# A change to a kernel

A Trainium2 kernel in raw Bass. Each change is traced through the code before it is run; then its result is given, and at the end why.

## The inputs

From the reference program:

~~~python
D_MODEL = 1024
BATCH = 1
SEQ = 512
DEPTH = 2
N_A_LAYERS = DEPTH // 2
N_B_LAYERS = DEPTH - N_A_LAYERS
CONV_WIDTH = 31
N_HEADS = 16
HEAD_DIM = D_MODEL // N_HEADS
D_FF = 4 * D_MODEL
D_PLE = 256
Q_BLOCK = 128
EPS = 1e-6
NEG_BIG = -1e30
DEPTH_2 = 1
LRU_WIDTH = 512
LRU_HEADS = 8
LRU_HEAD_DIM = LRU_WIDTH // LRU_HEADS
LRU_CONV = 4
LRU_C = 8.0
MOBA_HEADS = 8
MOBA_HEAD_DIM = 64
MOBA_WIDTH = MOBA_HEADS * MOBA_HEAD_DIM
MOBA_BLOCK = 256
MOBA_TOPK = 3
MOBA_Q_CHUNK = 16
MEM_LEN = 256
XATTN_HEADS = 4
XATTN_HEAD_DIM = 128
XATTN_WIDTH = XATTN_HEADS * XATTN_HEAD_DIM
N_BRANCH = 3
IN_COLS = 2 * LRU_WIDTH + 3 * MOBA_WIDTH + XATTN_WIDTH + N_BRANCH * D_MODEL
D_FF_2 = 3 * D_MODEL
FFN_CONV = 3
NORM_EPS = 1e-6
_drawn_inputs = setup_inputs
def setup_inputs(seed=0):
    out = dict(first_inputs(seed))
    for name, value in second_inputs(seed + 1).items():
        if name != "x":
            out[name + "_2"] = value
    return out
def setup_inputs(seed=0):
    import zlib
    import numpy as np
    out = dict(_drawn_inputs(seed))
    spreads = {}
    factors = {'mix_norm': 2.74,
     'conv_b_pw1': 5.219,
     'conv_b_dw': 2.767,
     'conv_ln_b': 5.596,
     'kv_norm': 4.45,
     'ple_norm': 8.0,
     'mix_norm_gain_2': 3.655,
     'lru_b_a_2': 29.157,
     'lru_b_x_2': 8.0,
     'mem_norm_gain_2': 8.0,
     'ffn_norm_gain_2': 10.471,
     'ffn_conv_b_2': 29.439,
     'final_norm_gain_2': 22.872,
     'lru_conv_b_2': 3.156}
    for name, (base, spread) in spreads.items():
        noise = np.random.default_rng([zlib.crc32(name.encode()), seed]).standard_normal(out[name].shape)
        drawn = base * np.exp(spread * noise) if base else spread * noise
        out[name] = __import__('jax').numpy.asarray(drawn.astype(out[name].dtype))
    for name, factor in factors.items():
        out[name] = (out[name] * factor).astype(out[name].dtype)
    return out
~~~

## The kernel

This version passes the check below. Parts that the changes do not touch are left out, as marked.

~~~python
from contextlib import ExitStack
import concourse.bass as bass
from concourse import mybir
F32 = mybir.dt.float32
F32R = mybir.dt.float32r
BF16 = mybir.dt.bfloat16
ALU = mybir.AluOpType
ACT = mybir.ActivationFunctionType
AX = mybir.AxisListType
P = 128
S = 512
D = 1024
KB = D // P
QB = S // P
SLAB = 16 * P
PART = SLAB // 2
RING = 4
AHEAD = RING - 1
TAPS = 31
POOL_TAPS = (9, 7, 7, 5)
PE_TAPS = (0, 0, 0, 5)
POOL_LEAD, CONV_LEAD = (4, 0, 0, 0), (11, 0, 0, 0)
EPS = 1e-6
MEM = 256
# ... lines 25 to 31 stand in the diff
PARAM_BLOCKS = [
    ("mix0", 8), ("mix1", 8), ("b_a1", 8), ("b_g1", 8), ("w_dw", 8 * TAPS), ("b_dw", 8), ("ln_g", 8), ("ln_b", 8),
    ("b_pw2", 8), ("kv", 8), ("ffn0", 8), ("ffn1", 8), ("ple0", 8), ("ple1", 8), ("final1", 8),
    ("mix2", 8), ("lru_w", 16), ("lru_b", 4), ("lru_ba", 4), ("lru_bx", 4), ("lam", 4), ("memg", 8),
# ... lines 36 to 42 left out
class Pos:
    def __init__(self, const, step=0, i=0):
        self.const, self.step, self.i = const, step, i
    def at(self, d=0):
        return self.const + d + self.step * self.i
    def slot(self, ring, d=0):
        return (self.const + d) % ring
    def turns(self, ring, d=0):
        assert self.step % ring == 0
        return (self.const + d) // ring + (self.step // ring) * self.i
    def plus(self, d):
        return Pos(self.const + d, self.step, self.i)
# ... lines 55 to 68 left out
def build(nc, hbm, out):
    led = Ledger()
    rows_of, freed_at, slab_at = [], [], []
    def phase(slabs=0, blks=0, rows=8, src=0, tiles=4, **more):
        at = {"slab": led.take("slab", slabs), "blk": led.take("blk", blks)}
# ... lines 74 to 76 left out
        for s, r in enumerate(of):
            b += 8 // r if r else tiles * (1 - s % 2)
# ... lines 79 to 90 left out
    memkv = phase(slabs=8, blks=8, rows=[8] * 4 + [0] * 4, src=8, tiles=2)
    ln = phase(split=8)
    pw2 = phase(slabs=8, src=12, blks=8, split=8, sq=8, acc=7, norm=1, stat=1)
# ... lines 94 to 100 left out
    gq = phase(slabs=8, blks=8, src=53)
# ... lines 102 to 125 left out
    with ExitStack() as ctx:
        def sb(name, shape, dt=F32, where=ctx):
            return where.enter_context(nc.sbuf_tensor(name, shape, dt))
        def sem(name):
            return ctx.enter_context(nc.semaphore(name))
# ... lines 131 to 140 left out
        inv_d = sb("inv_d", [P, P])
        ident, identb, tri = sb("ident", [P, P]), sb("identb", [P, P], BF16), sb("tri", [P, P], BF16)
        T = sb("T", [P, 4, S])
        U = sb("U", [P, 2, S])
        acc_sq, sqb = sb("acc_sq", [P, S]), sb("sqb", [P, 2, S])
# ... lines 146 to 149 left out
        rcol, colv = sb("rcol", [P, QB]), sb("colv", [P, QB])
        nmax, rsum, rinv = sb("nmax", [P, STATS]), sb("rsum", [P, STATS]), sb("rinv", [P, STATS])
        sp = sb("sp", [P, 8, 4])
        fin_gain, colv2 = sb("fin_gain", [P, KB]), sb("colv2", [P, QB])
        root, zeros = sb("root", [P, 2, QB]), sb("zeros", [P, QB])
# ... lines 155 to 160 left out
        with ExitStack() as lb:
            v_s, qT = sb("v_s", [P, QB, D], F32, lb), sb("qT", [P, KB, S], F32, lb)
# ... lines 163 to 169 left out
        with ExitStack() as lc:
# ... lines 171 to 178 left out
            with ExitStack() as c3:
                qm, vm = sb("qm", [P, 4, S], F32, c3), sb("vm", [P, QB, HALF], F32, c3)
# ... lines 181 to 184 left out
        km = mkv[:, :].rearrange("p (c s) -> p c s", c=4)
        big = u_pad[:, :, TAPS - 1:]
        bigs, proj_sb = (big, big1), kT
# ... lines 188 to 194 stand in the diff
        mem_sq = mkv[:, :].rearrange("p (k s) -> p k s", k=KB)
        SP_OPS = 9 + len(ATANH)
        conv_w, pool_w, prod_w = [], [], []
# ... lines 198 to 203 left out
        def pe_diag(s, n):
            return T[:, 2 * s, n * P:n * P + P] if n < 4 else U[:, 1, s * P:s * P + P]
        def conv_end(i, s=1):
            return conv_w[i].end + s + 1
        gp = ctx.enter_context(nc.psum_tensor("gp", [P, 4, S], F32))
        ms = ctx.enter_context(nc.psum_tensor("ms", [P, 4, S], F32))
# ... lines 210 to 228 left out
        m_hi, m_lo, p_hi_done, p_lo_done = sem("mem_hi"), sem("mem_lo"), sem("p_hi_done"), sem("p_lo_done")
        proj_stored, proj_back = [sem(f"proj_stored{i}") for i in range(2)], sem("proj_back")
        tap_done, pool_conv = sem("tap_product"), sem("pool_conv")
# ... lines 232 to 239 stand in the diff
        f_stat, f_v, f_exp, f_stored, f_chain = (
            sem("f_stat"), sem("f_v"), sem("f_exp"), sem("f_stored"), sem("f_chain"))
        wf_split, wf_hi_done, silu_done = sem("wf_split"), sem("wf_hi_done"), sem("silu_done")
# ... lines 243 to 248 left out
        c_eps, c_inv, root_done, diag_a, diag_v, row_done = (
# ... lines 250 to 252 left out
        diag_done, pe_tap_done = sem("tap_diagonal"), sem("pe_taps")
# ... lines 254 to 257 left out
        out_ready, stored = sem("out_ready"), sem("stored")
# ... lines 259 to 274 left out
        def _(q):
            def slab(pos, first):
                s = pos.slot(2)
                if not first:
                    q.wait_ge(w_lo_done, Pos(2 * pos.const, 2 * pos.step, pos.i).at(-2))
                at = Pos(slab_at[2 * pos.const], pos.step, pos.i).at()
                q.dma_start(raw[:, s], hbm["w"][at] if isinstance(at, int)
                            else hbm["w"][bass.ds(at, 1)].rearrange("a p n -> p (a n)")
                            ).then_inc(raw_ready[s], 16)
            def slabs(a, b):
                while a < 2:
                    slab(Pos(a), True)
                    a += 1
                while b > a:
                    n = 1
                    while a + n < b and slab_at[2 * (a + n)] == slab_at[2 * a] + n:
                        n += 1
                    if n % 2 or n < 4:
                        slab(Pos(a), False)
                        a += 1
                        continue
                    with q.Fori(0, n // 2) as i:
                        slab(Pos(a, 2, i), False)
                        slab(Pos(a + 1, 2, i), False)
                    a += n
# ... lines 300 to 313 left out
            q.dma_start(big, proj_hbm[0]).then_inc(proj_back, 16)
# ... lines 315 to 319 left out
            q.dma_start(negc_hbm, T[0:16, 3]).then_inc(f_stored, 16)
# ... lines 321 to 336 left out
            for t, name in ((wga, "w_a"), (wgx, "w_x")):
                q.wait_ge(wg_zero, 2)
                for hh in range(2):
                    q.dma_start(t[64 * hh:64 * hh + 64, :, 64 * hh:64 * hh + 64],
# ... lines 341 to 353 stand in the diff
            g.memset(identb[:], 0.0).then_inc(const_ready, 1)
            g.memset(tri[:], 0.0).then_inc(const_ready, 1)
            g.memset(inv_d[:], 1.0 / D).then_inc(const_ready, 1)
# ... lines 357 to 364 left out
            def slab(pos):
                src, at = part(pos)
                g.wait_ge(w_hi_done, pos.at(1))
                g.tensor_tensor(at(w_lo), src, f32(at(w_hi)), ALU.subtract).then_inc(w_lo_done, 1)
            def slabs(a, b):
                while a < b:
                    n = 1
                    while a + RING * n <= b and rows_of[a:a + RING] * n == rows_of[a:a + RING * n]:
                        n += 1
                    n -= 1
                    if n > 1:
                        with g.Fori(0, n) as i:
                            for s in range(RING):
                                slab(Pos(a + s, RING, i))
                        a += RING * n
                    else:
                        slab(Pos(a))
                        a += 1
            def add_taps(i, after):
                for n, (s, t) in enumerate(pool_w[i].steps):
                    g.wait_ge(tap_done, prod_w[i].at(s, t + 1))
                    if t >= 1:
                        g.wait_ge(pool_conv, pool_w[i].at(s, t - 1))
                    g.tensor_tensor(pool_sum[:, s], pool_sum[:, s], sqb[:, s], ALU.add).then_inc(pool_conv, 1)
                    for a in after.get(n, ()):
                        slab(Pos(a))
# ... lines 391 to 394 left out
                slab(Pos(s))
            add_taps(0, {0: [6], 3: [7], 6: [8], 9: [9], 12: [10], 15: [11]})
            p_low(0)
# ... lines 398 to 408 stand in the diff
            slabs(gq["slab"] + AHEAD, gxg["slab"] + AHEAD)
            g.wait_ge(lo_done, xat["split"] + 4)
            g.memset(wga[:], 0.0).then_inc(wg_zero, 1)
            g.memset(wgx[:], 0.0).then_inc(wg_zero, 1)
            g.memset(xap[:, :, 0:3], 0.0).then_inc(pad_zero, 1)
            slabs(gxg["slab"] + AHEAD, br[1]["slab"])
# ... lines 415 to 429 left out
            for a in range(AHEAD):
# ... lines 431 to 433 left out
            slabs(br[1]["slab"] + AHEAD, ffn2["slab"])
# ... lines 435 to 446 left out
        def _(pe):
# ... lines 448 to 456 left out
            def slab_ws(sp_, bp, x, k0=0, kk=8, n=S, ready=None, hook=None):
                s = sp_.slot(RING)
                cc = 8 // kk
                pe.wait_ge(w_lo_done, sp_.at(1))
                for c in range(cc):
                    b = free_bank(bp, c)
                    for k in range(kk):
                        if ready is not None and c == 0:
                            pe.wait_ge(lo_done, ready.at(k + 1))
                        at = (k * cc + c) * P
                        m = three(gp[:, b, 0:n], w_hi[:, s, at:at + P], w_lo[:, s, at:at + P],
                                  x[0][:, k0 + k, 0:n], x[1][:, k0 + k, 0:n], k == 0, k == kk - 1)
# ... lines 469 to 477 stand in the diff
                        xh, xl = x[0][:, k, t * P:t * P + P], x[1][:, k, t * P:t * P + P]
                        wh, wl = w_hi[:, s, at:at + 256], w_lo[:, s, at:at + 256]
                        m = three(gp[:, b, 0:256], xh, xl, wh, wl, k == 0, k == 7)
                    m.then_inc(blk_done, 1)
            def gemm(at, x, n_slabs=8, hook=None, ready=None):
                a = 0
                if hook or ready is not None:
# ... lines 485 to 495 left out
            def first_blocks(at, x, ready, n=2, hook=None, hook_k=8):
                sp_, bp = Pos(at["slab"]), Pos(at["blk"])
                banks = [free_bank(bp, c) for c in range(n)]
                for k in range(8):
# ... lines 500 to 502 left out
                    for c in range(n):
                        if k == 0:
                            pe.wait_ge(w_lo_done, sp_.at(c + 1))
                        s = sp_.slot(RING, c)
# ... lines 507 to 515 left out
            def stat(at, src_ready):
                pe.wait_ge(acc_done, src_ready)
                pe.matmul(ms[:, 0, :], inv_d[:], acc_sq[:], start=True, stop=True).then_inc(stat_done, 1)
            def col_stats():
                for t in range(QB):
                    m = pe.matmul(ms[:, 1, t:t + 1], acc_sq[:, t * P:t * P + P], inv_d[:, 0:1],
                                  start=True, stop=True, skip_group_check=True)
                m.then_inc(col_stat, 1)
            pe.wait_ge(const_ready, 8)
            def memory_stat():
                pe.wait_ge(msq_done, 1)
                pe.wait_ge(u_done, 1)
                for k in range(8):
                    m = pe.matmul(ms[:, 1, 0:MEM], inv_d[:], mem_sq[:, k], start=(k == 0), stop=(k == 7))
                m.then_inc(mstat_done, 1)
            def memory_turn():
                pe.wait_ge(mrstd_done, 1)
                pe.wait_ge(conv_done, conv_end(2, 0))
                for t in range(2):
                    m = pe.matmul(ms[:, 0, t:t + 1], U[:, 0, t * P:t * P + P], inv_d[:, 0:1], start=True, stop=True, skip_group_check=True)
# ... lines 536 to 542 left out
            def columns(src, at, start=True, stop=True):
                for t in range(QB):
                    m = pe.matmul(at[:, t:t + 1], src[:, t * P:t * P + P], inv_d[:, 0:1], start=start, stop=stop, skip_group_check=True)
                return m
            def clear_columns(at):
                pe.matmul(at[:, 0:QB], inv_d[:], zeros[:], start=True, stop=False, skip_group_check=True)
# ... lines 549 to 558 stand in the diff
            def pe_taps(s):
                pe.wait_ge(u_done, 7 + s)
                pe.wait_ge(diag_done, PE_TAPS[3] * (s + 1))
                for n in range(PE_TAPS[3]):
                    m = pe.matmul(ms[:, 1 + s, :], pe_diag(s, n), u_of(6 + s, TAPS - PE_TAPS[3] + n), start=(n == 0),
                                  stop=(n == PE_TAPS[3] - 1))
                m.then_inc(pe_tap_done, 1)
            first_blocks(pw1[0], A, x0["split"], hook=x_columns, hook_k=7)
            spread(0, x_diag, ms[:, 3])
            pair(0, 2)
            memory_stat()
            pair(1)
            pair(2)
# ... lines 572 to 579 stand in the diff
            pe.wait_ge(m_lo, 1)
            for s in range(4):
                slab_ws(Pos(memkv["slab"] + s), Pos(memkv["blk"] + s), M, n=MEM)
            def mean(k):
                pe.wait_ge(conv_done, conv_end(k // 2, k % 2))
                return pe.matmul(ms[:, 0, :], inv_d[:], big[:, k], start=(k == 0), stop=(k == 7), skip_group_check=True)
            pe.wait_ge(mcol_done, 1)
# ... lines 587 to 602 stand in the diff
                f = ffn[l]
                src = pw2 if l == 0 else wo
                gemm(f, X, ready=src["split"], hook=lambda: stat(f, src["acc"] + 7))
# ... lines 606 to 614 left out
            def kv_stats():
                stat(gq, gate[0]["acc"] + 7)
                col_stats()
            first_blocks(gq, B, gate[0]["split"], hook=kv_stats)
            rest_of(gq, B, 2, 8)
# ... lines 620 to 625 left out
            with pe.Fori(0, 2) as i:
                for s in range(2):
                    slab_xs(Pos(gv["slab"] + 2 * s, 4, i), Pos(gv["blk"] + 4 * s, 8, i), A, 4)
            def head_attention(at, n, queries, keys, values, before):
                t0, N = at["step"], 4 * n
                def S_(i):
                    j, qb = i // 4, ROW_TILE[i % 4]
                    w, bank = (qb + 1) * P, (ms, gp)[i % 2]
# ... lines 634 to 638 left out
                    for hh in range(2):
                        r = slice(64 * hh, 64 * hh + 64)
                        pe.matmul(bank[:, hh, 0:w], queries[r, j, qb * P:qb * P + P], keys[r, j, 0:w], start=True, stop=False)
                    for hh in range(2):
                        pe.matmul(bank[:, hh, qb * P:w], identb[:], tri[:], start=False, stop=True).then_inc(scored, 1)
# ... lines 644 to 652 left out
                def V_(i):
# ... lines 654 to 657 left out
                    for kb in range(qb + 1):
                        for hh in range(2):
                            c = j * P + 64 * hh
                            m = pe.matmul(gp[64 * hh:64 * hh + 64, 2 + j % 2, qb * P:qb * P + P], values[:, kb, c:c + 64],
                                          probT[(2 * i + hh) % 4][:, kb * P:kb * P + P], start=(kb == 0), stop=(kb == qb),
                                          skip_group_check=True)
# ... lines 664 to 674 left out
            def c_stats():
                pe.wait_ge(acc_done, gate[1]["acc"] + 7)
                columns(acc_sq, ms[:, 1])
                pe.wait_ge(fin_acc, 7)
                columns(acc_fin, ms[:, 1, QB:]).then_inc(col_stat, 1)
            first_blocks(gqx, A, fin["split"], n=3, hook=c_stats, hook_k=6)
            spread(2, fin_diag, ms[:, 0])
            rest_of(gqx, A, 3, 4)
            spread(3, var_diag, ms[:, 2])
            def memory_attention():
# ... lines 685 to 700 left out
                def V_(i):
# ... lines 702 to 707 left out
                    for kb in range(2):
                        m = pe.matmul(gp[:, 2 + j % 2, t * P:t * P + P], mv[:, kb, j * P:j * P + P],
                                      probT[i % 4][:, kb * P:kb * P + P], start=(kb == 0), stop=(kb == 1), skip_group_check=True)
# ... lines 711 to 751 left out
            for s in range(2):
                slab_xs(Pos(gvm["slab"] + 2 * s), Pos(gvm["blk"] + 4 * s), A, 4)
# ... lines 754 to 767 left out
            clear_columns(ms[:, 1])
            pe.wait_ge(acc_done, f["acc"] + 6)
            columns(acc_sq, ms[:, 1], False, False)
            pe.wait_ge(sq_done, f["sq"] + 8)
            columns(sqb[:, 1], ms[:, 1], False, True).then_inc(stat_x, 1)
            spread(4, end_diag, ms[:, 0])
            spread(4, end_diag, ms[:, 2])
        @block.scalar
        def _(act):
            def next_w(pos):
                if not pos.step and pos.const + AHEAD >= NS:
                    return
                src, at = part(pos, AHEAD)
                s = pos.slot(RING, AHEAD)
                act.wait_ge(raw_ready[s // 2], 16 * (pos.turns(RING, AHEAD) + 1))
                if pos.const > 0:
                    b = freed_at[pos.const - 1]
                    act.wait_ge(blk_done, Pos(b, freed_at[pos.const - 1 + pos.step] - b, pos.i).at())
                act.activation(at(w_hi), src, ACT.Copy).then_inc(w_hi_done, 1)
            def next_of(at, s):
                next_w(Pos(at["slab"] + s))
            def square(c, at):
                if c >= 3:
                    act.wait_ge(acc_done, at["acc"] + c - 2)
                dst = acc_sq[:] if c == 0 else sqb[:, c % 2]
                act.activation(dst, h[:, c], ACT.Square).then_inc(sq_done, 1)
# ... lines 794 to 816 left out
            def diagonal(n, diag):
                act.wait_ge(root_done, n + 1)
                for t in range(2, QB):
                    act.activation(diag[:, t * P:t * P + P], ident[:], ACT.Copy, scale=root[:, n % 2, t:t + 1]).then_inc(diag_a, 1)
# ... lines 821 to 825 left out
            diagonal(0, x_diag)
            next_w(Pos(0))
            def memory_squares():
                act.wait_ge(mem_ready, 16)
                act.activation(mem_sq, mem_raw[:], ACT.Square).then_inc(msq_done, 1)
# ... lines 831 to 835 left out
            def sigmoid(i, s):
                wait_evac(act, Pos(pw1[i]["blk"]), 2 * s + 1)
                act.activation(T[:, 2 * s + 1], T[:, 2 * s + 1], ACT.Sigmoid, bias=col("b_g1", 2 * i + s)).then_inc(sg_done, 1)
            def tap_products(i, after, hooks):
                for n, (s, t) in enumerate(prod_w[i].steps):
# ... lines 841 to 847 left out
                    else:
                        if t >= 2:
                            act.wait_ge(pool_conv, pool_w[i].at(s, t - 2))
                        m = act.activation(sqb[:, s], src, ACT.Copy, scale=col("w_dw", 8 * t + c))
                    m.then_inc(tap_done, 1)
                    for a in after.get(n, ()):
                        next_w(Pos(a - AHEAD))
# ... lines 855 to 867 left out
            def diagonals(s):
                act.wait_ge(row_done, 1)
# ... lines 870 to 875 left out
            def memory_high():
                act.wait_ge(mscaled, 8)
                act.activation(M[0], mem_raw[:], ACT.Copy).then_inc(m_hi, 1)
            def memory_root():
                act.wait_ge(mvar_done, 1)
                act.activation(U[:, 0, 0:MEM], var[:, 0:MEM], ACT.Sqrt).then_inc(mrstd_done, 1)
            def memory_values(s):
                bp = Pos(memkv["blk"] + 4 + 2 * s)
                if not s:
                    act.wait_ge(mcol_done, 1)
                for t in range(2):
                    wait_blk(act, bp, t)
                    act.activation(mv[:, t, 256 * s:256 * s + 256], gp[:, bp.slot(4, t), 0:256], ACT.Copy, scale=mcol[:, t:t + 1]
                                   ).then_inc(evac[bp.slot(4, t)], 1)
            sigmoid(0, 0)
            next_w(Pos(1))
            next_w(Pos(2))
# ... lines 893 to 900 left out
            next_w(Pos(17 - AHEAD))
            p_high(1)
            tap_products(2, {2: [18], 4: [19], 6: [20], 9: [21], 11: [22]},
                         {1: lambda: diagonals(0), 3: lambda: diagonals(1), 5: lambda: sigmoid(3, 0), 10: lambda: sigmoid(3, 1),
# ... lines 905 to 917 stand in the diff
            for k in range(8):
                act.wait_ge(normed, k + 1)
                if k >= 2:
                    act.wait_ge(lo_done, ln["split"] + k - 1)
# ... lines 922 to 934 stand in the diff
                next_w(pos)
                act.wait_ge(full, fu.at(k + 1))
                act.activation(H_[0][:, k], U[:, k % 2], ACT.Copy).then_inc(hi_done, 1)
            def last_norm_parts(c):
# ... lines 939 to 942 left out
                dst = acc_fin[:] if c == 0 else U[:, c % 2]
                act.activation(dst, h[:, c], ACT.Square, scale=col("final1", c)).then_inc(fin_sq, 1)
                act.activation(a_hi[:, c], h[:, c], ACT.Copy, scale=fin_gain[:, c:c + 1]).then_inc(hi_done, 1)
            def ffn_layer(l, X, H_):
                f = ffn[l]
                fu = f["full"]
                for k in range(8):
                    if k == 0:
                        finish_norm(pw2 if l == 0 else wo)
                    up_hi(Pos(f["slab"] + k), Pos(fu), H_, k)
                with act.Fori(0, 3) as i:
                    for s in range(8):
                        next_w(Pos(f["slab"] + 8 + s, 16, i))
                    for k in range(8):
                        up_hi(Pos(f["slab"] + 16 + k, 16, i), Pos(fu + 8, 8, i), H_, k)
                for k in range(8):
                    next_of(f, 56 + k)
                    prep(k, X, "ple%d" % l, f, lambda: wait_evac(act, Pos(f["blk"] + 56), k))
                g = gate[l]
                for c in range(9):
                    if c < 8:
                        next_of(g, c)
# ... lines 965 to 967 left out
                        act.activation(ms[:, 2 + c % 2], T[:, c % 2], ACT.Sigmoid).then_inc(sg_done, 1)
# ... lines 969 to 977 left out
            for s in range(8):
                next_of(gq, s)
# ... lines 980 to 988 left out
            for s in range(8):
                next_of(gk, s)
                if s == 0:
                    act.wait_ge(f_v, 2)
                    act.activation(T[0:16, 2], T[0:16, 1], ACT.Exp, scale=-1.0).then_inc(f_exp, 1)
            for s in range(4):
                next_of(gv, 2 * s)
                next_of(gv, 2 * s + 1)
# ... lines 997 to 1027 left out
            next_of(gqx, 0)
            act.wait_ge(col_var, 2)
            root_of(2, colv2[:], 2.0 ** 20)
            diagonal(2, fin_diag)
            act.activation(rcol[:], colv2[:], ACT.Sqrt).then_inc(col_done, 1)
            root_of(3, colv[:], 2.0 ** 20)
            diagonal(3, var_diag)
            for s in range(1, 4):
                next_of(gqx, s)
            def memory_attention():
# ... lines 1038 to 1052 left out
                for i in range(N + 3):
# ... lines 1054 to 1059 left out
                    if i in (9, 13):
                        next_of(gxg, i // 4 - 2)
                H_(3)
            memory_attention()
            def branch(n):
                at = br[n]
                for half in range(2):
                    bp = Pos(at["blk"] + 8 * half)
                    for s in range(6):
                        next_of(at, 6 * half + s)
                        if s < 4:
                            wait_evac(act, bp, s)
                            act.activation(T[:, s], T[:, s], ACT.Sigmoid).then_inc(sg_done, 1)
            for s in range(2, 8):
                next_of(gxg, s)
# ... lines 1075 to 1094 left out
            def gate_sigmoid(half, s):
                wait_evac(act, Pos(br[2]["blk"] + 8 * half), s)
                act.activation(T[:, s], T[:, s], ACT.Sigmoid).then_inc(sg_done, 1)
            for half in range(2):
                for s in range(2):
                    next_of(br[2], 6 * half + s)
# ... lines 1101 to 1128 left out
            def gu(sp_, gl, fu, k):
# ... lines 1130 to 1136 left out
                act.activation(T[:, k % 2], T[:, k % 2], ACT.Gelu_apprx_tanh, bias=bias).then_inc(gelu_done, 1)
                act.wait_ge(full, fu.at(k + 1))
                act.activation(a_hi[:, k], U[:, k % 2], ACT.Copy).then_inc(hi_done, 1)
            for k in range(8):
                gu(Pos(f["slab"] + 2 * k), Pos(0), Pos(f["full"]), k)
            with act.Fori(0, 2) as i:
                for s in range(8):
                    next_w(Pos(f["slab"] + 16 + s, 24, i))
                for k in range(8):
                    gu(Pos(f["slab"] + 24 + 2 * k, 24, i), Pos(24, 24, i), Pos(f["full"] + 8, 8, i), k)
            for k in range(8):
                next_of(f, 64 + k)
# ... lines 1149 to 1155 left out
            diagonal(4, end_diag)
            act.wait_ge(row_done, 6)
            act.activation(rstd[:], ms[:, 2], ACT.Copy).then_inc(rows_copied, 1)
        @block.vector
        def _(v):
            def tt(o, a, b, op):
                return v.tensor_tensor(o, a, b, op)
            def stt(o, a, s, b, op0, op1):
                return v.scalar_tensor_tensor(o, a, s, b, op0, op1)
            def low(at, n, o, full_ap, hi):
                v.wait_ge(hi_done, at + n + 1)
                tt(o, full_ap, f32(hi), ALU.subtract).then_inc(lo_done, 1)
# ... lines 1168 to 1170 left out
            def add_square(at, k):
# ... lines 1172 to 1176 left out
                tt(acc_sq[:], acc_sq[:], sqb[:, k % 2], ALU.add).then_inc(acc_done, 1)
# ... lines 1178 to 1184 left out
            def norm(at):
# ... lines 1186 to 1188 left out
                v.tensor_scalar(var[:], ms[:, 0], EPS, None, ALU.add).then_inc(eps_done, 1)
                finish_var(at)
            def norm_col(n):
                v.wait_ge(col_stat, n + 1)
                v.tensor_scalar(colv[:], ms[:, 1, 0:QB], EPS, None, ALU.add).then_inc(col_eps, 1)
                v.wait_ge(col_eps, n + 1)
                v.reciprocal(colv[:], colv[:]).then_inc(col_var, 1)
            def scaled(o, bp, c):
                wait_blk(v, bp, c)
                b = bp.slot(4, c)
                tt(o, gp[:, b], rstd[:], ALU.mult).then_inc(evac[b], 1)
            v.wait_ge(par_ready, 16)
            tt(fin_gain[:], col("final1", 0, KB), col("mix2", 0, KB), ALU.mult).then_inc(fin_gain_done, 1)
            for s in range(2):
                src, at = part(Pos(s))
                v.wait_ge(w_hi_done, s + 1)
                tt(at(w_lo), src, f32(at(w_hi)), ALU.subtract).then_inc(w_lo_done, 1)
# ... lines 1206 to 1209 left out
            def inverse_column(n, src):
                v.tensor_scalar(colv[:], src, EPS, 2.0 ** -20, ALU.add, ALU.mult).then_inc(c_eps, 1)
                v.wait_ge(c_eps, n + 1)
                v.reciprocal(colv[:], colv[:]).then_inc(c_inv, 1)
            def diagonal(n, diag):
                v.wait_ge(root_done, n + 1)
                for t in range(2):
                    v.tensor_scalar(diag[:, t * P:t * P + P], ident[:], root[:, n % 2, t:t + 1], None, ALU.mult).then_inc(diag_v, 1)
            v.wait_ge(stat_x, 1)
            inverse_column(0, ms[:, 1, 0:QB])
            v.wait_ge(const_ready, 8)
            diagonal(0, x_diag)
            v.wait_ge(pad_zero, 1)
            def out_a(i, s):
# ... lines 1224 to 1226 left out
                tt(ms[:, 1 + s], gp[:, b], rstd[:], ALU.mult).then_inc(evac[b], 1)
            def out_g(i, s):
                scaled(T[:, 2 * s + 1], Pos(pw1[i]["blk"]), 2 * s + 1)
            def make_u(i, s):
# ... lines 1231 to 1233 left out
                stt(u_of(c, TAPS - 1), ms[:, 1 + s], col("b_a1", c), T[:, 2 * s + 1], ALU.add, ALU.mult).then_inc(u_done, 1)
            def tap(i, s, n):
                c, t = 2 * i + s, POOL_TAPS[i] + n
                src, sum_ = u_of(c, t), conv_bank(i, s)
                if n == 0 and i == 3:
                    v.wait_ge(pe_tap_done, s + 1)
                    m = stt(sum_, src, col("w_dw", 8 * t + c), sum_, ALU.mult, ALU.add)
# ... lines 1241 to 1245 left out
                else:
                    v.wait_ge(conv_done, conv_w[i].at(s, n - 1))
                    m = stt(sum_, src, col("w_dw", 8 * t + c), sum_, ALU.mult, ALU.add)
                m.then_inc(conv_done, 1)
            def whole(i, s):
                v.wait_ge(conv_done, conv_w[i].at(s, TAPS - POOL_TAPS[i] - PE_TAPS[i] - 1))
                v.wait_ge(pool_conv, pool_w[i].at(s, POOL_TAPS[i] - 2))
                tt(u_of(2 * i + s, TAPS - 1), conv_bank(i, s), pool_sum[:, s], ALU.add).then_inc(conv_done, 1)
            def memory_norm():
                v.wait_ge(mstat_done, 1)
                v.tensor_scalar(var[:, 0:MEM], ms[:, 1, 0:MEM], EPS, None, ALU.add).then_inc(meps_done, 1)
# ... lines 1257 to 1261 left out
            def memory_keys():
                for c in range(4):
                    bp = Pos(memkv["blk"])
                    wait_blk(v, bp, c)
                    tt(mk[:, c, :], gp[:, bp.slot(4, c), 0:MEM], U[:, 0, 0:MEM], ALU.mult).then_inc(evac[bp.slot(4, c)], 1)
            def conv(i):
                for s, n in conv_w[i].steps:
# ... lines 1269 to 1276 left out
                    if i == 0 and s == 1 and n == STAT_TAP:
# ... lines 1278 to 1285 left out
                    if i == 3 and s == 1 and n == COLUMN_TAP:
                        memory_column()
                    if i == 3 and s == 1 and n == KEYS_TAP:
# ... lines 1289 to 1291 left out
            v.wait_ge(row_done, 1)
# ... lines 1293 to 1297 left out
            conv(0)
            conv(1)
            conv(2)
            conv(3)
# ... lines 1302 to 1308 stand in the diff
            for k in range(9):
                if k < 8:
                    tt(big[:, k], big[:, k], ms[:, 1], ALU.mult).then_inc(normed, 1)
                if k == 1:
                    wait_blk(v, Pos(memkv["blk"]), 7)
                if k >= 1:
                    low(ln["split"], k - 1, b_lo[:, k - 1], U[:, (k - 1) % 2], b_hi[:, k - 1])
            for k in range(9):
                if k < 8:
                    bp = Pos(pw2["blk"])
                    wait_blk(v, bp, k)
                    stt(h[:, k], gp[:, bp.slot(4, k)], col("b_pw2", k), h[:, k], ALU.add, ALU.add).then_inc(evac[bp.slot(4, k)], 1)
                if k >= 1:
                    prep(pw2, k - 1, A, "ffn0")
            def up_block(bp, c, spl, H_, k):
                scaled(T[:, k % 4], bp, c)
                wait_evac(v, bp, c)
                stt(U[:, k % 2], T[:, k % 4], 0.0, T[:, k % 4], ALU.max, ALU.mult).then_inc(full, 1)
                if k >= 1:
                    low_hid(spl, H_, k - 1)
            def low_hid(spl, H_, k):
                v.wait_ge(hi_done, spl.at(k + 1))
                tt(H_[1][:, k], U[:, k % 2], f32(H_[0][:, k]), ALU.subtract).then_inc(lo_done, 1)
            def add_h(bp, k):
                wait_blk(v, bp, k)
                b = bp.slot(4, k)
                tt(h[:, k], gp[:, b], h[:, k], ALU.add).then_inc(evac[b], 1)
            def ffn_layer(l, X, H_):
                f = ffn[l]
                n = pw2 if l == 0 else wo
# ... lines 1339 to 1358 left out
                scaled(T[:, 0], bp, 0)
                for c in range(9):
                    if c < 7:
                        scaled(T[:, (c + 1) % 2], bp, c + 1)
                    if c < 8:
# ... lines 1364 to 1366 left out
                        tt(ms[:, 2 + c % 2], ms[:, 2 + c % 2], bigs[l][:, c], ALU.mult).then_inc(gm_done, 1)
                        v.wait_ge(gm_done, g["gm"] + c + 1)
                        tt(h[:, c], ms[:, 2 + c % 2], h[:, c], ALU.add).then_inc(hg_done, 1)
                    if c >= 1:
                        if l == 0:
                            prep(g, c - 1, B, "mix1")
                        else:
# ... lines 1374 to 1377 left out
                            if k >= 1:
# ... lines 1379 to 1381 left out
                                tt(acc_fin[:], acc_fin[:], U[:, k % 2], ALU.add).then_inc(fin_acc, 1)
# ... lines 1383 to 1386 left out
            for k in range(8):
                bp = Pos(gq["blk"])
# ... lines 1389 to 1394 left out
                if k == 5:
                    v.wait_ge(wf_hi_done, 1)
                    tt(wf_lo[:, :, 0:16], wf[:], f32(wf_hi[:, :, 0:16]), ALU.subtract).then_inc(wf_split, 1)
            def v_blocks(at, dst, n):
                for s in range(n):
                    for t in range(QB):
# ... lines 1401 to 1406 left out
            f_, ax, e, z, z2, pl = T[R, 0], T[R, 1], T[R, 2], T[R, 3], U[R, 0], U[R, 1]
# ... lines 1408 to 1412 left out
            def log1p_z(e, z, z2, rd, lk):
                lk(v.tensor_scalar(z2, e, 2.0, None, ALU.add))
                lk(v.reciprocal(rd, z2))
                lk(tt(z, e, rd, ALU.mult))
                lk(tt(z2, z, z, ALU.mult))
            def log1p_series(z, z2, pl, lk):
                lk(v.tensor_scalar(pl, z2, ATANH[-1], None, ALU.mult))
                for cf in ATANH[-2::-1]:
                    lk(stt(pl, pl, cf, z2, ALU.add, ALU.mult))
                lk(stt(pl, pl, 1.0, z, ALU.add, ALU.mult))
            for k in range(8):
                scaled(kT[:, k], Pos(gk["blk"]), k)
                if k == 0:
                    v.wait_ge(f_stat, 1)
                    link(tt(f_, ms[R, 2], rstd[R], ALU.mult))
                    v.tensor_scalar(f_, f_, par[R, COL["b_f"]:COL["b_f"] + 1], None, ALU.add).then_inc(f_v, 1)
# ... lines 1429 to 1435 left out
                if k == 5:
# ... lines 1437 to 1439 left out
                    v.tensor_tensor_scan(z, z2, pl, 0.0, ALU.mult, ALU.add).then_inc(f_v, 1)
            v.wait_ge(col_done, 1)
            v_blocks(gv, v_s, 4)
            def head_attention(at, X, k0, n, bias_of, ready):
                t0, N = at["step"], 4 * n
                def B_(s):
# ... lines 1446 to 1453 left out
                    v.tensor_tensor_reduce(prob_of[2 * qb + hh][:, 0:w], (ms, gp)[s // 2 % 2][:, hh, 0:w], bias_of(2 * j + hh, qb, w), -1.0, 3e38,
                                           ALU.add, ALU.min, nmax[:, s % 8:s % 8 + 1]).then_inc(biased, 1)
# ... lines 1456 to 1463 left out
                def L_(j):
                    v.wait_ge(hi_done, at["split"] + j + 1)
                    tt(X[1][:, k0 + j], gp[:, 2 + j % 2], f32(X[0][:, k0 + j]), ALU.subtract).then_inc(lo_done, 1)
# ... lines 1467 to 1506 left out
            tt(colv2[:], colv2[:], colv[:], ALU.mult).then_inc(col_var, 1)
            diagonal(2, fin_diag)
            diagonal(3, var_diag)
            v.wait_ge(row_done, 3)
# ... lines 1511 to 1516 left out
            v.wait_ge(row_done, 4)
            v.tensor_copy(var[:], ms[:, 2]).then_inc(fin_rows, 1)
            def memory_attention():
# ... lines 1520 to 1531 left out
                def L_(j):
                    v.wait_ge(hi_done, at["split"] + j + 1)
                    tt(b_lo[:, 4 + j], gp[:, 2 + j % 2], f32(b_hi[:, 4 + j]), ALU.subtract).then_inc(lo_done, 1)
# ... lines 1535 to 1543 left out
            def branch(n, last=False):
                at = br[n]
                for half in range(2):
# ... lines 1547 to 1551 left out
                    for c in range(4):
# ... lines 1553 to 1555 left out
                        if n == 2:
                            tt(m, gp[:, b], T[:, c], ALU.mult).then_inc(evac[b], 1)
                        else:
                            tt(T[:, c], gp[:, b], T[:, c], ALU.mult).then_inc(evac[b], 1)
                            wait_evac(v, bp, 4 + c)
                            tt(m, m, T[:, c], ALU.add).then_inc(gm_done, 1)
# ... lines 1562 to 1594 left out
            def lru_scan(j):
                link_l(v.tensor_tensor_scan(ms[:, 2], km[:, 2], ms[:, 3], 0.0, ALU.mult, ALU.add))
                v.wait_ge(gelu_done, j + 1)
                tt(ms[:, 3], ms[:, 2], ga[:, j], ALU.mult).then_inc(l_y, 1)
# ... lines 1599 to 1602 left out
            def gate_out(half, c):
# ... lines 1604 to 1607 left out
                tt(merged[:, 4 * half + c], gp[:, b], T[:, c], ALU.mult).then_inc(evac[b], 1)
# ... lines 1609 to 1655 left out
            def gu(bp, gl, ge, spl, k, w_of):
# ... lines 1657 to 1659 left out
                v.tensor_scalar(T[:, g], gpad[:, g, 0:S], w_of(k, 0), None, ALU.mult).then_inc(g_chain, 1)
                for t in range(1, 3):
                    v.wait_ge(g_chain, gl.at(3 * k + t))
                    stt(T[:, g], gpad[:, g, t:t + S], w_of(k, t), T[:, g], ALU.mult, ALU.add).then_inc(g_chain, 1)
# ... lines 1664 to 1666 left out
                tt(U[:, g], T[:, 2 + g], T[:, g], ALU.mult).then_inc(full, 1)
# ... lines 1668 to 1686 left out
            v.wait_ge(row_done, 5)
# ... lines 1688 to 1780 left out
~~~

## The check

Each version is built for the chip and then run in the instruction-level simulator with its race detector on. The run must end, and the outputs must be finite and agree with the reference within bounds. A version can fail by a data race, a semaphore race, a deadlock, NaN or inf, wrong values, a read of memory that it has not written, or a refusal by the build. The simulator fills memory that was never written with NaN and refuses most reads of bytes that still belong to an earlier tile.

## Change 1, to the kernel above

~~~diff
--- before.py
+++ after.py
@@ -25,7 +25,7 @@
 HALF = 512
 NEG = -1e30
 OUT_TAP, U_TAP = ((7, 14), (3, 10), (6, 14)), ((17, 20), (8, 14), (10, 18))
-STAT_TAP, COLUMN_TAP, KEYS_TAP = 3, 4, 13
+STAT_TAP, COLUMN_TAP, KEYS_TAP = 3, 4, 11
 STATS = 8
 ROW_TILE = (0, 3, 1, 2)
 ATANH = [1.0 / (2 * k + 1) for k in range(1, 9)]
@@ -188,7 +188,8 @@
         prob, probT = T, (U[:, 1, :], acc_sq, sqb[:, 0, :], sqb[:, 1, :])
         prob_of = (T[:, 2, 3 * P:], T[:, 3, 3 * P:], U[:, 0, 0:2 * P], U[:, 0, 2 * P:],
                    T[:, 2, 0:3 * P], T[:, 3, 0:3 * P], T[:, 0, :], T[:, 1, :])
-        x_diag, ln_diag, fin_diag, var_diag, end_diag = T[:, 0], T[:, 0], T[:, 2], T[:, 3], T[:, 2]
+        x_diag, ln_diag, fin_diag, var_diag, end_diag = T[:, 0], T[:, 1], T[:, 2], T[:, 3], T[:, 2]
+        lsq = (T[:, 0], T[:, 1], T[:, 2], T[:, 3], U[:, 0], U[:, 1], sqb[:, 0], sqb[:, 1])
         dt_i = mybir.dt.int32
         M = [b_lo[:, 4 * i:4 * i + 4].rearrange("p a (c s) -> p (a c) s", c=2) for i in range(2)]
         mcol = sb("mcol", [P, 2])
@@ -232,8 +233,8 @@
         full = sem("full")
         sg_done = sem("sigmoid_done")
         u_done, conv_done = sem("u_done"), sem("conv_done")
-        mean_done, centred, csq_done, cvar_done, normed = (
-            sem("mean_done"), sem("centred"), sem("csq_done"), sem("cvar_done"), sem("normed"))
+        mean_done, centred, csq_done, cvar_done, cpair_done, clast_done, normed = (
+            sem("mean_done"), sem("centred"), sem("csq_done"), sem("cvar_done"), sem("cpair_done"), sem("clast_done"), sem("normed"))
         gm_done, hg_done = sem("gated"), sem("h_gated")
         h_done = sem("h_done")
         fin_gain_done, fin_sq, fin_acc, fin_chain = sem("fin_gain"), sem("fin_sq"), sem("fin_acc"), sem("fin_chain")
@@ -341,13 +342,13 @@
                                 hbm[name][:, hh].rearrange("j i o -> i j o")).then_inc(wg_ready, 16)
             slabs(gxg["slab"] // 2 + 3, NS // 2)
             o_v = out
-            for a, b in ((2, 4), (4, 6), (0, 2), (6, 7), (7, 8)):
+            for a, b in ((2, 4), (4, 6), (6, 8), (0, 2)):
                 if a:
                     q.wait_ge(out_ready, b - 2)
                 else:
                     q.wait_ge(out_first, 2)
                 q.dma_start(o_v[:, a:b], h[:, a:b]).then_inc(stored, 16)
-            q.wait_ge(stored, 80)
+            q.wait_ge(stored, 64)
         @block.gpsimd
         def _(g):
             g.memset(ident[:], 0.0).then_inc(const_ready, 1)
@@ -398,11 +399,15 @@
             add_taps(1, {0: [12], 2: [13], 5: [14], 8: [15], 10: [16]})
             slab(Pos(17))
             p_low(1)
-            add_taps(2, {2: [18], 4: [19], 6: [20], 9: [21], 11: [22]})
             g.wait_ge(m_hi, 1)
             g.tensor_tensor(M[1], mem_raw[:], f32(M[0]), ALU.subtract).then_inc(m_lo, 1)
+            add_taps(2, {2: [18], 4: [19], 6: [20], 9: [21], 11: [22]})
             add_taps(3, {1: [23], 3: [24], 4: [25], 5: [26], 7: [27]})
-            slabs(pw2["slab"], gq["slab"] + AHEAD)
+            slab(Pos(pw2["slab"]))
+            for n, k in enumerate((0, 2, 4)):
+                g.wait_ge(csq_done, k + 2)
+                g.tensor_tensor(lsq[k], lsq[k], lsq[k + 1], ALU.add).then_inc(cpair_done, 1)
+            slabs(pw2["slab"] + 1, gq["slab"] + AHEAD)
             g.wait_ge(hg_done, gate[0]["hg"] + 8)
             g.memset(f32(wf_hi[:]), 0.0).then_inc(wf_zero, 1)
             g.memset(f32(wf_lo[:]), 0.0).then_inc(wf_zero, 1)
@@ -469,9 +474,9 @@
                     m.then_inc(blk_done, 1)
                     if hook and c == 0:
                         hook()
-            def slab_xs(sp_, bp, x, tiles, first=0):
+            def slab_xs(sp_, bp, x, tiles):
                 pe.wait_ge(w_lo_done, sp_.at(2))
-                for t in range(first, first + tiles):
+                for t in range(tiles):
                     b = free_bank(bp, t)
                     for k in range(8):
                         s, at = sp_.slot(RING, k // 4), k % 4 * 256
@@ -549,10 +554,7 @@
             def spread(n, diag, bank):
                 pe.wait_ge(diag_v, 2 * n + 2)
                 pe.wait_ge(diag_a, 2 * n + 2)
-                for t in range(QB):
-                    m = pe.matmul(bank[:, t * P:t * P + P], inv_d[:], diag[:, t * P:t * P + P], start=True, stop=True,
-                                  skip_group_check=True)
-                m.then_inc(row_done, 1)
+                pe.matmul(bank, inv_d[:], diag, start=True, stop=True).then_inc(row_done, 1)
             def x_columns():
                 pe.wait_ge(acc_done, x0["acc"] + 7)
                 columns(acc_sq, ms[:, 1]).then_inc(stat_x, 1)
@@ -572,8 +574,8 @@
             project(0, 0)
             project(0, 1)
             pair(3)
+            pe_taps(0)
             project(1, 0)
-            pe_taps(0)
             pe_taps(1)
             project(1, 1)
             memory_turn()
@@ -587,16 +589,16 @@
             for k in range(6):
                 mean(k)
             slab_xs(Pos(memkv["slab"] + 4), Pos(memkv["blk"] + 4), M, 2)
-            slab_xs(Pos(memkv["slab"] + 6), Pos(memkv["blk"] + 6), M, 1)
+            slab_xs(Pos(memkv["slab"] + 6), Pos(memkv["blk"] + 6), M, 2)
             mean(6)
             mean(7).then_inc(mean_done, 1)
-            for k in range(8):
-                pe.wait_ge(csq_done, k + 1)
-                if k == 0:
-                    clear_columns(ms[:, 3])
-                columns(sqb[:, k % 2], ms[:, 3], False, k == 7).then_inc(cvar_done, 1)
+            clear_columns(ms[:, 3])
+            for n, k in enumerate((0, 2, 4)):
+                pe.wait_ge(cpair_done, n + 1)
+                columns(lsq[k], ms[:, 3], False, False)
+            pe.wait_ge(clast_done, 1)
+            columns(lsq[6], ms[:, 3], False, True).then_inc(cvar_done, 1)
             spread(1, ln_diag, ms[:, 1])
-            slab_xs(Pos(memkv["slab"] + 6), Pos(memkv["blk"] + 6), M, 1, 1)
             first_blocks(pw2, B, ln["split"])
             rest_of(pw2, B, 2, 8)
             def ffn_layer(l, X, H_):
@@ -905,13 +907,15 @@
                           12: lambda: projected(1, 0, 4)})
             tap_products(3, {4: [23], 5: [24], 6: [25], 7: [26], 9: [27]}, {1: lambda: projected(1, 4, 5), 3: lambda: projected(1, 5, 8)})
             memory_values(0)
+            memory_values(1)
+            next_w(Pos(28 - AHEAD))
+            next_w(Pos(29 - AHEAD))
             act.wait_ge(proj_stored[1], 16)
             for k in range(8):
                 act.wait_ge(centred, k + 1)
-                if k >= 2:
-                    act.wait_ge(cvar_done, k - 1)
-                act.activation(sqb[:, k % 2], big[:, k], ACT.Square).then_inc(csq_done, 1)
-            next_w(Pos(28 - AHEAD))
+                act.activation(lsq[k], big[:, k], ACT.Square).then_inc(csq_done, 1)
+            next_w(Pos(30 - AHEAD))
+            next_w(Pos(31 - AHEAD))
             act.wait_ge(c_inv, 2)
             root_of(1, colv[:])
             diagonal(1, ln_diag)
@@ -922,13 +926,10 @@
                 act.activation(U[:, k % 2], big[:, k], ACT.Silu, bias=col("ln_b", k), scale=col("ln_g", k)).then_inc(silu_done, 1)
                 act.wait_ge(silu_done, k + 1)
                 act.activation(b_hi[:, k], U[:, k % 2], ACT.Copy).then_inc(hi_done, 1)
-                if k == 0:
-                    next_w(Pos(29 - AHEAD))
-            memory_values(1)
-            next_w(Pos(30 - AHEAD))
             def add_and_prep(at, X, gain, split_at=None, bp0=None):
                 for k in range(8):
-                    next_of(at, k)
+                    if at is not pw2 or k:
+                        next_of(at, k)
                     prep(k, X, gain, at, lambda: wait_evac(act, Pos(at["blk"]), k))
             add_and_prep(pw2, A, "ffn0")
             def up_hi(pos, fu, H_, k):
@@ -1302,7 +1303,9 @@
             v.wait_ge(mean_done, 1)
             for k in range(8):
                 tt(big[:, k], big[:, k], ms[:, 0], ALU.subtract).then_inc(centred, 1)
-            v.wait_ge(cvar_done, 8)
+            v.wait_ge(csq_done, 8)
+            tt(lsq[6], lsq[6], lsq[7], ALU.add).then_inc(clast_done, 1)
+            v.wait_ge(cvar_done, 1)
             inverse_column(1, ms[:, 3, 0:QB])
             diagonal(1, ln_diag)
             v.wait_ge(row_done, 2)
~~~

### Trace

1. Hunks in order.
 - `KEYS_TAP` 13 → 11: place of `memory_keys` in DVE's `conv(3)`.
 - `ln_diag` T[:,0] → T[:,1]; new `lsq` = T0..3, U0, U1, sqb0, sqb1.
 - Semaphores `cpair_done` and `clast_done` added.
 - Output DMAs five → four, final wait 80 → 64.
 - Pool: M[1] subtract before `add_taps(2)`; slab `pw2["slab"]` alone, three pair adds, then slabs from +1.
 - PE `slab_xs`: `first` dropped.
 - PE `spread`: four matmuls → one of 512 columns.
 - PE: `pe_taps(0)` before `project(1, 0)`.
 - PE: memkv slabs 6,7 with both tiles before `mean(6)`; variance columns from four pair sums into ms[:,3].
 - ACT: `memory_values(1)` and `next_w` moved, squares to eight buffers, `next_of(pw2, 0)` skipped.
 - DVE: adds lsq[6]+lsq[7], waits `cvar_done` 1.

2. Keys tap. DVE has 31-5-5 = 21 taps per half in `conv(3)`, so n = 11 exists and follows COLUMN_TAP 4. The pool lists put 23 in `add_taps(3)`, and `pw2["slab"]` follows 27, so memkv is 20..27 and pw2 starts at 28. Keys need slab 23: ACT fills its high half after product 4, Pool its low half after sum 1. Neither waits for a DVE tap after 11. This closes.

3. Outputs. Chunks (2,4), (4,6), (6,8) wait `out_ready` 2, 4, 6; (0,2) waits `out_first` 2. The old last value was also 6. Four DMAs at 16 give 64. All eight chunks are stored once.

4. Pool's M[1]. Could `m_hi` depend on `add_taps(2)`? ACT's hooks in `tap_products(2)` are 1, 3, 5, 10, 12, none of them `memory_high`; those in `tap_products(3)` are `projected`. Its call therefore lies in the omitted lines ahead of `tap_products(2)`, or inside one of those helpers. If ahead, ACT sets `m_hi` before issuing the products of round 2, so nothing it waits on can need Pool's round 2. Could M[1]'s bytes (b_lo[:,4:8]) still be read by `project(1, ...)`? `p_lo`'s location is omitted. The printed order of the earlier version let M[1] be written before `projected(1,4,..)` ran in round 3, so `project(1,1)` was not held off from it by Pool. No conflict follows from a printed line.

5. `pe_taps(0)` earlier. It waits `u_done` 7 and `diag_done` 5. ACT blocks at hook 12 in `projected(1,0,4)` until PE runs `project(1,0)`. Does `u_done` 7 need ACT past 12? The diagonals come at hook 1 and `sigmoid(3,0)` at hook 5; `pair(3)` precedes on PE; DVE's `make_u` for round 3 sits at tap 10 of `conv(2)` by U_TAP. Within `conv(2)` the DVE waits on Pool are in `whole`, whose counts come after `conv_w[i].end`, so tap 10 is free of them. No cycle.

6. memkv values. `slab_xs(..+6, .., M, 2)` waits w_lo 28. Pool makes slab 27 after sum 7 of round 3; ACT makes its high half after product 9. In alternating order product 9 = (1,4) waits `pool_conv` for (1,2), Pool sum 5, before slab 27. Blocks 6,7 use the banks that keys 2,3 held, evacuated by `memory_keys` on DVE. ACT's `memory_values(1)` waits blocks 6,7, which PE reaches after means 0..5 (rounds 0..2 of conv) and `memory_values(0)`'s blocks. PE does not need ACT's squares first. No cycle.

7. Slab accounting. Old ACT issued next_w 25, 26, 27, then `next_of(pw2,0)` = 28. New issues 25, 26 before the squares, 27, 28 after, and skips k = 0 only for pw2. Each is made once in order. next_w(25), (26) fill 28, 29, freeing 24, 25: block +6. next_w(27), (28) fill 30, 31, freeing 26, 27: block +8, done before `mean(6)`. Raw pair 14 waits w_lo 26, pair 15 waits 28; slab 27's low half is from `add_taps(3)`. Neither needs Pool's slab 28. Where the sync queue places pair 15 relative to the `proj_back` load is in omitted lines; that is a residual risk since slabs 30, 31 are now wanted before the SiLU. Pool's `slabs` from 29 compares `rows_of` itself and steps by RING, so shifted grouping keeps slots.

8. Pool's new wait. slab(28) needs w_hi 29, from next_w(25), before the squares. Pair adds wait csq 2, 4, 6. Squares wait `centred`, DVE; `centred` waits `mean_done`, PE; that needs `conv_done`, whose Pool part is `add_taps(3)`, already past. PE then waits cpair 1, 2, 3 and clast 1; DVE waits csq 8. ACT never waits inside the squares on cpair. Acyclic.

9. Buffer lifetimes. T0, T2, U1 hold tap diagonals: DVE tap 0 of round 3 waits `pe_tap_done`, and `centred` follows. T1, T3 were read by `make_u` on DVE before. U0 holds the memory rstd: read by PE's `memory_turn` (before `mean_done`) and by DVE's `memory_keys` (before `centred`). sqb: Pool's last read counts in `pool_conv`, which `whole` waits. ACT waits `centred` k+1 for each write.
 T1 is next written by `diagonal(1, ln_diag)`: Pool read it in pair 0, PE waits cpair 1, `cvar_done` follows PE's columns, and DVE waits `cvar_done` before `inverse_column`. U0 and U1 are rewritten by SiLU after `normed`, later still; sqb later in `prep`. Closed.

10. Operands. Pool adds are SBUF only, fp32. DVE's add has both inputs at partition 0, the same quadrant, so the Trainium skill's VectorE hang condition about differing quadrants does not apply. Eight squares: (0+1), (2+3), (4+5) by Pool, (6+7) by DVE; columns k = 0, 2, 4, 6 sum all eight times 1/D. Values agree apart from rounding.

11. PSUM bank ms[:,3]. `clear_columns` now runs without waiting for a square. Who may still touch the bank? `mean(7)` has waited `conv_end(3,1)`, after every DVE conv access; ACT's `projected` hooks precede its last products, whose `tap_done` reaches PE through Pool and `whole`. DVE then reads ms[:,0] while PE writes ms[:,3], a different bank. The clear has start=True over columns 0..3, the rest accumulate with start=False; the Trainium skill's PSUM page says such matmuls add where the bit is set, and no other start hits this bank between. Good.

12. `spread`. Same stationary inv_d, disjoint column blocks, so one matmul gives the same 512 columns, exactly one 2 KiB bank. `row_done` still rises by one. Dropping `skip_group_check` matters only with an open group. For spread 1, ms[:,1] last held `pe_taps(0)`, closed with stop, while the means and columns sit in ms[:,0] and ms[:,3]. For spread 4, the columns in ms[:,1] are another bank. At spread 2, could attention's scores leave ms[:,0] open? The later `stat` already starts the whole bank with the check on and stops it. Closed as far as printed.

13. Removed waits: `cvar_done` pacing of sqb by two is unneeded with eight buffers. The printed `slab_xs` callers pass no `first`.

14. Weighing. No fault followed. The riskiest new access is ACT's squares into U[:,0] and T, closed by `act.wait_ge(centred, k + 1)`; the other is the reuse of T[:,1], closed by `v.wait_ge(cvar_done, 1)`. What remains open is the omitted sync-queue order for slabs 30, 31, and `memory_high`'s exact place. The forecast is that the version passes.

Verdict before the run: it passes the check (chance of passing: 80 in 100).

### Result

The version passed the check. It also gave the right result on a Trainium2 chip.

## Why change 1 passed

A near version failed with a semaphore race:

~~~text
SemaphoreRace: DVE (I-12430) increments semaphore 159:cpair_done from 3 to 4 and is not ordered after PE (I-1759)'s wait for it >= 1, which can be met by Pool (I-633) (incremented it to 1) and also by this update: on hardware the wait may pass after either.
~~~

From that version to this one:

~~~diff
--- before.py
+++ after.py
@@ -234,6 +234,6 @@
         sg_done = sem("sigmoid_done")
         u_done, conv_done = sem("u_done"), sem("conv_done")
-        mean_done, centred, csq_done, cvar_done, cpair_done, normed = (
-            sem("mean_done"), sem("centred"), sem("csq_done"), sem("cvar_done"), sem("cpair_done"), sem("normed"))
+        mean_done, centred, csq_done, cvar_done, cpair_done, clast_done, normed = (
+            sem("mean_done"), sem("centred"), sem("csq_done"), sem("cvar_done"), sem("cpair_done"), sem("clast_done"), sem("normed"))
         gm_done, hg_done = sem("gated"), sem("h_gated")
         h_done = sem("h_done")
@@ -597,5 +597,5 @@
                 pe.wait_ge(cpair_done, n + 1)
                 columns(lsq[k], ms[:, 3], False, False)
-            pe.wait_ge(cpair_done, 4)
+            pe.wait_ge(clast_done, 1)
             columns(lsq[6], ms[:, 3], False, True).then_inc(cvar_done, 1)
             spread(1, ln_diag, ms[:, 1])
@@ -1305,5 +1305,5 @@
                 tt(big[:, k], big[:, k], ms[:, 0], ALU.subtract).then_inc(centred, 1)
             v.wait_ge(csq_done, 8)
-            tt(lsq[6], lsq[6], lsq[7], ALU.add).then_inc(cpair_done, 1)
+            tt(lsq[6], lsq[6], lsq[7], ALU.add).then_inc(clast_done, 1)
             v.wait_ge(cvar_done, 1)
             inverse_column(1, ms[:, 3, 0:QB])
~~~

The change splits the pair sums between two engines, which is where it could most easily have broken. Pool adds pairs 0, 2 and 4 and increments `cpair_done`. DVE adds the fourth pair and increments `clast_done`. PE waits `cpair_done, n + 1` before each of the first three `columns(lsq[k], ...)`, and `clast_done, 1` before the last.

In the near version DVE's add incremented `cpair_done` as well. It waited only for `csq_done` 8, so nothing ordered it after Pool's adds or after PE's waits. The message names exactly this: DVE's update is not ordered after PE's wait for >= 1, which Pool's increment can meet and DVE's can also meet. PE could then have read `lsq[0]` before Pool had summed it.

The deciding rule comes from the message: no unordered increment from another engine may be able to meet a wait in place of the increment that the wait counts. In the passing code `cpair_done` has Pool as its only printed incrementer, and `clast_done` has one increment and one waited value. The squares are kept off live bytes by `act.wait_ge(centred, k + 1)`, and `T[:, 1]` is kept for its pair add by `v.wait_ge(cvar_done, 1)`.

The trace in hindsight. The forecast was right. Steps 8 and 9 decided it: the wait cycle and the reuse of the eight square buffers were followed to their waits. One risk stayed untested: step 8 lists "cpair 1, 2, 3 and clast 1" but never asks who increments each semaphore, and that is the fault of the near version. Steps 4 and 7 rested on left-out lines (`memory_high`'s place, the sync-queue order), step 6 on an assumed alternating step order. The pass settles those doubts for the simulator, and the chip run gave the right result.

To carry over. When a reduction is split between two engines, list every incrementer of each semaphore the consumer waits on; an engine whose update is ordered neither after the earlier waits nor after the increments those waits count may meet one of those waits in place of a counted increment: give it its own semaphore, as here, or order its update by a wait.
